# RMS-normed dilated attention, convolution and memory attention branches with output projection

A Trainium2 kernel in raw Bass for eight cores, and a series of changes to it. Each change is traced through the code, then its result is given.

For each sequence the kernel normalizes and transposes `x` into `hT`, projects it with streamed weight blocks, and runs dilated attention, convolution and memory-attention branches before an output projection. Weights pass through two stages: `convert` copies a block on the Pool queue into the DRAM scratch `ws`, and `w_issue` loads it on the SP queue into one of `NW` = 6 slots of `wp`. A dry pass collects the order of weight requests in `plan`, and `wst` counts how many entries have been converted, issued and consumed. Every operation is recorded in `Prog` with the keys it reads and writes, so a reader can wait only for writers recorded before it. Each DMA takes its semaphore in turn from its channel, and `norm_transpose` is a generator whose steps are interleaved with the first Q/K projections.

## The inputs

The reference program's inputs, by name, type and shape, before any split over the cores:

~~~text
x: float32 [16, 2048, 2048]
mem: float32 [16, 256, 2048]
norm_g: float32 [2048]
mem_norm_g: float32 [2048]
w_in: float32 [2048, 17408]
attn_q_norm: float32 [3, 128]
attn_k_norm: float32 [3, 128]
conv_w: float32 [3, 1024]
mem_w_kv: float32 [2048, 2048]
mem_q_norm: float32 [256]
mem_k_norm: float32 [256]
w_br_attn: float32 [512, 2048]
w_br_conv: float32 [1024, 2048]
w_br_mem: float32 [1024, 2048]
w_out: float32 [2048, 2048]
~~~

## The kernel

This version passes the check below. Parts that the changes do not touch are left out, as marked.

~~~python
import contextlib
import numpy as np
import ml_dtypes
import concourse.bass as bass
import concourse.mybir as mybir
from concourse.bass_utils import run_bass_kernel_spmd
F32 = mybir.dt.float32
BF16 = mybir.dt.bfloat16
AF = mybir.ActivationFunctionType
ALU = mybir.AluOpType
S = 2048
D = 2048
NKC = 16
INC = 17408
EPS = 1e-6
NW = 6
DEPTH = NW - 1
C_Q, C_K, C_V, C_ZA = 0, 1536, 3072, 4608
C_CB, C_CC, C_CV, C_CZ = 5120, 6144, 7168, 8192
C_MQ, C_MZ, C_G = 9216, 10240, 11264
DIL = (1, 4, 16)
class _Op:
    __slots__ = ("eng", "fn", "reads", "writes", "is_dma", "token", "pre", "deps", "need_sig", "idx")
class _Chan:
    def __init__(self, sems):
        self.sems = sems
        self.n = 0
def _parts(keys):
    out = []
    for k in keys:
        if isinstance(k, tuple) and k[0] == "bo" and len(k) == 2:
            out.extend(("bo", k[1], c) for c in range(4))
        else:
            out.append(k)
    return tuple(out)
class Prog:
    ENGS = ("pe", "act", "dve", "pool", "sp")
    def __init__(self, dry):
        self.dry = dry
        self.ops = []
    def op(self, eng, fn, reads=(), writes=()):
        if self.dry:
            return
        o = _Op()
        o.eng, o.fn, o.reads, o.writes, o.is_dma = eng, fn, _parts(reads), _parts(writes), False
        o.token = None
        o.pre = None
        self.ops.append(o)
    def dma(self, eng, fn, chan, reads=(), writes=()):
        if self.dry:
            return
        o = _Op()
        o.eng, o.fn, o.reads, o.writes, o.is_dma = eng, fn, _parts(reads), _parts(writes), True
        n = chan.n
        chan.n += 1
        R = len(chan.sems)
        o.token = (chan.sems[n % R], 16 * (n // R + 1))
        o.pre = (chan.sems[n % R], 16 * (n // R)) if n >= R else None
        self.ops.append(o)
    def analyze(self, eng_sems, epoch=4096):
# ... lines 61 to 100 left out
        for o in self.ops:
            if o.need_sig and not o.is_dma:
                n = cnt[o.eng]
                cnt[o.eng] += 1
                sems = eng_sems[o.eng]
                assert n // epoch < len(sems), "not enough engine semaphores"
                o.token = (sems[n // epoch], n % epoch + 1)
        return cnt
# ... lines 109 to 126 left out
def build(nseq=2, debug=False):
    nc = bass.Bass("TRN2", target_bir_lowering=False)
    def din(name, shape, dt=F32):
        return nc.dram_tensor(name, list(shape), dt, kind="ExternalInput").ap()
# ... lines 131 to 149 left out
    y = nc.dram_tensor("y", [nseq, S, D], F32, kind="ExternalOutput").ap()
    dbg = None
    if debug:
        dbg = nc.dram_tensor("dbg", [128, 36 * 2048], BF16, kind="ExternalOutput").ap()
    def dscr(name, nblk, nk):
        return nc.dram_tensor(name, [nblk, 128, nk, 128], BF16, kind="Internal").ap()
    ws = {
# ... lines 157 to 161 left out
        "out": nc.dram_tensor("ws_out", [16, 128, 4, 512], BF16, kind="Internal").ap(),
    }
    mts = nc.dram_tensor("mts", [4, 128, 16, 512], BF16, kind="Internal").ap()
# ... lines 165 to 174 left out
    with es:
        def sb(name, shape, dt):
            return es.enter_context(nc.sbuf_tensor(name, list(shape), dt))
        hT = sb("hT", [128, 16, 2048], BF16)
        bo = sb("bo", [128, 20, 2048], BF16)
        Db = sb("Db", [128, 4, 2048], BF16)
        wp = sb("wp", [128, NW, 2048], BF16)
        tmp = sb("tmp", [128, 7, 512], F32)
        ub = sb("ub", [128, 2, 514], F32)
# ... lines 184 to 195 left out
        psb = [es.enter_context(nc.psum_tensor("ps%d" % i, [128, 512], F32)) for i in range(8)]
        def sem(name):
            return es.enter_context(nc.semaphore(name))
        eng_sems = {e: [sem("s_%s_%d" % (e, i)) for i in range(6)] for e in ("pe", "act", "dve", "pool")}
        eng_sems["sp"] = []
        ch_w = _Chan([sem("c_w%d" % i) for i in range(NW)])
        ch_cv = _Chan([sem("c_cv%d" % i) for i in range(8)])
        ch_x = _Chan([sem("c_x%d" % i) for i in range(4)])
# ... lines 204 to 207 left out
        def emit_all(P, plan):
            ps_idle = list(range(8))
            def ps_alloc():
                assert ps_idle, "all psum banks live"
                return ps_idle.pop(0)
            def ps_free(i):
                assert i not in ps_idle
                ps_idle.append(i)
            def PSB(i):
                return ("ps", i)
            def T(i):
                return tmp[:, i, :]
            def TB(i):
                return tmp[:, i, :].bitcast(BF16)
            def TK(i):
                return ("tmp", i)
            def BO(j, c=None):
                return ("bo", j) if c is None else ("bo", j, c)
            def mm(out, lhsT, rhs, start, stop, reads, writes):
                P.op("pe", lambda e: e.matmul(out, lhsT, rhs, start=start, stop=stop, skip_group_check=True),
                     reads, writes)
            def act(out, in_, func, reads, writes, scale=None, bias=None, accum_out=None):
                kw = {}
                if scale is not None:
                    kw["scale"] = scale
                if bias is not None:
                    kw["bias"] = bias
                if accum_out is not None:
                    kw["accum_out"] = accum_out
                P.op("act", lambda e: e.activation(out=out, in_=in_, func=func, **kw), reads, writes)
            def tt(eng, out, in0, in1, op, reads, writes):
                P.op(eng, lambda e: e.tensor_tensor(out=out, in0=in0, in1=in1, op=op), reads, writes)
            def stt(out, in0, scalar, in1, op0, op1, reads, writes):
                P.op("dve", lambda e: e.scalar_tensor_tensor(out=out, in0=in0, scalar=scalar, in1=in1,
                                                             op0=op0, op1=op1), reads, writes)
            def ts(eng, out, in0, scalar1, op0, reads, writes):
                P.op(eng, lambda e: e.tensor_scalar(out=out, in0=in0, scalar1=scalar1, scalar2=None, op0=op0),
                     reads, writes)
            def cp(eng, out, in_, reads, writes):
                if eng == "act":
                    P.op("act", lambda e: e.activation(out=out, in_=in_, func=AF.Copy), reads, writes)
                else:
                    P.op(eng, lambda e: e.tensor_copy(out=out, in_=in_), reads, writes)
            wst = {"req": [], "issued": 0, "consumed": 0, "conv": 0, "cap": 3, "gate": []}
            CONV_AHEAD = 32
            def w_convert_upto(n):
                paced = wst["cap"] + 3 * max(0, wst["consumed"] - NW) // 2
                while wst["conv"] < min(len(plan), n, paced):
                    for (name, j) in plan[wst["conv"]]:
                        convert(name, j, wst["gate"])
                    wst["conv"] += 1
            def w_issue(n):
                desc = plan[n]
                slot = n % NW
                off = 0
                for (name, j) in desc:
                    nk = wnk[name]
                    dst = wp[:, slot, off * 128:(off + nk) * 128]
                    src = ws[name][j].rearrange("p k c -> p (k c)")
                    P.dma("sp", lambda e, dst=dst, src=src: e.dma_start(out=dst, in_=src), ch_w,
                          reads=[("ws", name, j)], writes=[("w", slot)])
                    off += nk
            def w_prefetch(limit):
                w_convert_upto(limit + CONV_AHEAD - NW)
                while wst["issued"] < min(len(plan), limit):
                    w_issue(wst["issued"])
                    wst["issued"] += 1
            def wget_group(descs, hold=0):
                descs = [tuple(d) for d in descs]
                if P.dry:
                    wst["req"].extend(descs)
                    return [(None, None)] * len(descs)
                n0 = wst["consumed"]
                assert len(descs) <= NW
                for i, d in enumerate(descs):
                    assert plan[n0 + i] == d, (n0 + i, plan[n0 + i], d)
                w_convert_upto(n0 + CONV_AHEAD)
                while wst["issued"] < min(len(plan), n0 + NW - hold):
                    w_issue(wst["issued"])
                    wst["issued"] += 1
                wst["consumed"] += len(descs)
                out = []
                for i in range(len(descs)):
                    slot = (n0 + i) % NW
                    out.append((wp[:, slot, :].rearrange("p (k c) -> p k c", c=128), ("w", slot)))
                return out
            def wget(*desc):
                return wget_group([desc])[0]
            conv_done = set()
            def convert(name, j, gate):
                if (name, j) in conv_done:
                    return
                conv_done.add((name, j))
                dst = ws[name][j]
                src = wsrc[name][j // 4, j % 4] if name == "out" else wsrc[name][j]
                P.dma("pool", lambda e: e.dma_start(out=dst, in_=src), ch_cv, reads=gate, writes=[("ws", name, j)])
            def cdma(dst, src, key):
                P.dma("sp", lambda e: e.dma_start(out=dst, in_=src, allow_slow_non_contiguous=True), ch_c, writes=[key])
            def constants():
                with nc.allow_non_contiguous_dma(reason="tiny const loads"):
                    cdma(gq[:], attn_q_norm.rearrange("g e -> e g"), "gq")
                    cdma(gk[:], attn_k_norm.rearrange("g e -> e g"), "gk")
                    cdma(m01[:], c_m01, "m01")
                    cdma(m2[:], c_m2, "m2")
                    cdma(m0[:], c_m0, "m0")
                    cdma(cw[:], conv_w.rearrange("j (c p) -> p j c", p=128), "cw")
                    cdma(gmq[:], mem_q_norm.rearrange("(e p) -> p e", p=128), "gmq")
                    cdma(gmk[:], mem_k_norm.rearrange("(e p) -> p e", p=128), "gmk")
# ... lines 316 to 318 left out
            def norm_transpose(tiles, xslots, eng, first):
                nx = len(xslots)
                xs = [bo[:, k:k + 2, :].rearrange("p a b -> p (a b)").bitcast(F32) for k in xslots]
                xk = [[BO(k), BO(k + 1)] for k in xslots]
                if first:
                    gb, gbk = bo[:, 8:10, :].rearrange("p a b -> p (a b)").bitcast(F32), [BO(8), BO(9)]
                else:
                    gb, gbk = tmp[:, 0:4, :].rearrange("p a b -> p (a b)"), [TK(k) for k in range(4)]
                hb = [Db[:, 0, :], Db[:, 1, :]]
                hbk = [[("mT", k) for k in range(4)], [("mT", k) for k in range(4, 8)]]
                nt = len(tiles)
                chan = ch_n if eng == "pool" else ch_x
                def load(i):
                    src = tiles[i][0]
                    P.dma(eng, lambda e, s3=i % nx, src=src: e.dma_start(out=xs[s3], in_=src), chan, writes=xk[i % nx])
                def gain(i):
                    gvec = tiles[i][1]
                    if i == 0 or tiles[i - 1][1] is not gvec:
                        P.dma(eng, lambda e: e.dma_start(out=gb, in_=gvec.partition_broadcast(128)), chan, writes=gbk)
                def stats(i):
                    s3, s = i % nx, i % 2
                    ssq = sml[:, s:s + 1]
                    lnv = sml[:, 2 + s:3 + s]
                    rstd = sml[:, 4 + s:5 + s]
                    act(hb[s], xs[s3], AF.Square, xk[s3], hbk[s] + [("ssq", s)], accum_out=ssq)
                    act(lnv, ssq, AF.Ln, [("ssq", s)], [("lnv", s)], scale=1.0 / D, bias=EPS)
                    act(rstd, lnv, AF.Exp, [("lnv", s)], [("rstd", s)], scale=-0.5)
                def scaled(i):
                    s3, s = i % nx, i % 2
                    rstd = sml[:, 4 + s:5 + s]
                    stt(hb[s], xs[s3], rstd, gb, ALU.mult, ALU.mult, xk[s3] + gbk + [("rstd", s)], hbk[s])
                def turned(i):
                    s = i % 2
                    dstT, col, dst_keys = tiles[i][2:5]
                    for half in range(2):
                        b_ = ps_alloc()
                        pv = psb[b_][:].bitcast(BF16)
                        for q in range(8):
                            kc = half * 8 + q
                            o_ = pv[:, q * 128:(q + 1) * 128]
                            i_ = hb[s][:, kc * 128:(kc + 1) * 128]
                            P.op("pe", lambda e, o_=o_, i_=i_: e.transpose(o_, i_, ident[:]),
                                 hbk[s] + ["ident"], [PSB(b_)])
                        dst = dstT[:, half * 8:(half + 1) * 8, col:col + 128]
                        srcp = pv.rearrange("p (q t) -> p q t", t=128)
                        cp("act" if half == 0 else "dve", dst, srcp, [], [PSB(b_)] + dst_keys[half])
                        ps_free(b_)
                def prepared(i):
                    if i:
                        gain(i)
                    stats(i)
                    scaled(i)
                    if i + nx < nt:
                        load(i + nx)
                load(0)
                gain(0)
                for i in range(1, min(nx, nt)):
                    load(i)
                yield
                if first:
                    for i in range(0, nt, 4):
                        n = min(4, nt - i)
                        for k in range(n + 2):
                            if k >= 2:
                                turned(i + k - 2)
                                yield
                            if k < n:
                                prepared(i + k)
                                yield
                    return
                for i in range(nt + 1):
                    if i >= 1:
                        turned(i - 1)
                    if i < nt:
                        prepared(i)
                    yield
            def HT(*cs):
                return [("hT", half, c) for half in range(2) for c in cs]
            def proj_fm(wv, wk, c):
                b_ = ps_alloc()
                for kc in range(NKC):
                    mm(psb[b_][:], wv[:, kc, :], hT[:, kc, c * 512:(c + 1) * 512], kc == 0, kc == NKC - 1,
                       [wk] + HT(c), [PSB(b_)])
                return b_
            def rms_a(banks, t_sq):
                sqv = TB(t_sq)
                for i, b_ in enumerate(banks):
                    act(sqv[:, i * 512:(i + 1) * 512], psb[b_][:], AF.Square, [], [PSB(b_), TK(t_sq)])
            def rms_b1(banks, t_sq):
                sqv = TB(t_sq)
                n = len(banks)
                sb_ = ps_alloc()
                for i in range(n):
                    mm(psb[sb_][:], ones[:], sqv[:, i * 512:(i + 1) * 512], i == 0, i == n - 1,
                       ["ones", TK(t_sq)], [PSB(sb_)])
                return sb_
            def rms_b2(banks, sb_, gains, outs, out_keys, ndim, t_r, view=None):
                view = view or (lambda a: a)
                act(T(t_r), psb[sb_][:], AF.Ln, [], [PSB(sb_), TK(t_r)], scale=1.0 / ndim, bias=EPS)
                ps_free(sb_)
                act(T(t_r), T(t_r), AF.Exp, [], [TK(t_r)], scale=-0.5)
                for i, b_ in enumerate(banks):
                    stt(outs[i], view(psb[b_][:]), gains[i], view(T(t_r)), ALU.mult, ALU.mult,
                        [TK(t_r)] + gains_keys, [PSB(b_)] + out_keys[i])
                    ps_free(b_)
            pend = []
            def flush_pending():
                todo = pend[:]
                del pend[:]
                for f in todo:
                    f()
            rr = {"n": 0}
            def qk_chunk(wv, wk, c, gain, dst, out_key):
                out, view = dst
                b_ = proj_fm(wv, wk, c)
                flush_pending()
                k = rr["n"] % 2
                rr["n"] += 1
                t_sq, t_r = (0, 1) if k == 0 else (5, 4)
                rms_a([b_], t_sq)
                def fin():
                    sb_ = rms_b1([b_], t_sq)
                    rms_b2([b_], sb_, [gain], [out], [out_key], 128, t_r, view)
                pend.append(fin)
            gains_keys = ["gq", "gk", "gmq", "gmk"]
            def silu_exp(zb, t):
                act(T(t), psb[zb][:], AF.Exp, [], [PSB(zb), TK(t)], scale=-1.0)
                act(T(t), T(t), AF.Ln, [], [TK(t)], bias=1.0)
                act(T(t), T(t), AF.Exp, [], [TK(t)], scale=-1.0)
            ykeys = []
            MK = [("mT", k) for k in range(4)]
            MV = [("mT", k) for k in range(4, 8)]
            def memrows(si):
                if si == 0:
                    return bo[:, 10:12, :].rearrange("p a b -> p (a b)").rearrange("p (k t) -> p k t", t=256), [BO(10), BO(11)]
                return (Db[:, 2:4, :].rearrange("p a b -> p (a b)").rearrange("p (k t) -> p k t", t=256),
                        [("mT", k) for k in range(8, 16)])
            def norms(si, xslots, eng):
                mhT, MH = memrows(si)
                tiles = [(x[si, i * 128:(i + 1) * 128, :], norm_g, hT, i * 128, [[("hT", 0, i // 4)], [("hT", 1, i // 4)]])
                         for i in range(16)]
                tiles += [(mem[si, i * 128:(i + 1) * 128, :], mem_norm_g, mhT, i * 128, [MH, MH]) for i in range(2)]
                return norm_transpose(tiles, xslots, eng, si == 0)
            for si in range(nseq):
# ... lines 463 to 465 left out
                def mem_keys(mh):
                    banks = []
                    for e in range(2):
                        wv, wk = wget(("kv", mh * 2 + e))
                        b_ = ps_alloc()
                        if not P.dry:
                            for kc in range(NKC):
                                mm(psb[b_][:, 0:256], wv[:, kc, :], mhT[:, kc, :], kc == 0, kc == NKC - 1,
                                   [wk] + MH, [PSB(b_)])
                        banks.append(b_)
# ... lines 476 to 513 left out
                def convw(j):
                    return wget_group([[("in", (cb_ + j * 128) // 128)] for cb_ in (C_CZ, C_CB, C_CC, C_CV)])
# ... lines 516 to 548 left out
                MSQ, MMQ = [("mT", 8), ("mT", 9)], [("mT", 10), ("mT", 11)]
                MP = [[("mT", 12), ("mT", 13)], [("mT", 14), ("mT", 15)]]
                def mem_q(u):
                    qb = []
                    for e in range(2):
                        qb.append(proj_fm(u["wq"][e][0], u["wq"][e][1], u["c"]))
                        act(sqt[:, e * 512:(e + 1) * 512], psb[qb[e]][:], AF.Square, [], [PSB(qb[e])] + MSQ)
                    u["qb"] = qb
                def mem_rms(u):
                    sb_ = ps_alloc()
                    for e in range(2):
                        mm(psb[sb_][:], ones[:], sqt[:, e * 512:(e + 1) * 512], e == 0, e == 1, ["ones"] + MSQ,
                           [PSB(sb_)])
                    rms_b2(u["qb"], sb_, [gmq[:, 0:1], gmq[:, 1:2]], [mqt[:, 0:512], mqt[:, 512:1024]],
                           [MMQ, MMQ], 256, 0)
                def mem_scores(u):
                    mh = u["mh"]
                    pk, pT = MP[u["n"] % 2], pts[u["n"] % 2]
                    stb = [ps_alloc(), ps_alloc()]
                    for mt in range(2):
                        for e in range(2):
                            mm(psb[stb[mt]][:], mkT[:, mh * 2 + e, mt * 128:(mt + 1) * 128],
                               mqt[:, e * 512:(e + 1) * 512], e == 0, e == 1, MK + MMQ, [PSB(stb[mt])])
                    for mt in range(2):
                        act(pT[:, mt * 512:(mt + 1) * 512], psb[stb[mt]][:], AF.Exp, [], [PSB(stb[mt])] + pk,
                            scale=256 ** -0.5)
                        ps_free(stb[mt])
                def mem_values(u):
# ... lines 577 to 580 left out
                    for mt in range(2):
                        mm(psb[dnb][:], ones[:], pT[:, mt * 512:(mt + 1) * 512], mt == 0, mt == 1, ["ones"] + pk,
                           [PSB(dnb)])
                    for e in range(2):
                        for mt in range(2):
                            mm(psb[mob[e]][:], mv[:, mt, mh * 256 + e * 128:mh * 256 + (e + 1) * 128],
                               pT[:, mt * 512:(mt + 1) * 512], mt == 0, mt == 1, MV + pk, [PSB(mob[e])])
                    act(T(1), psb[dnb][:], AF.Ln, [], [PSB(dnb), TK(1)])
                    ps_free(dnb)
                    u["mob"] = mob
                def mem_z(u):
                    u["zb"] = []
                    for e in range(2):
                        zb = proj_fm(u["wz"][e][0], u["wz"][e][1], u["c"])
                        u["zb"].append(zb)
                        act(T(2 + e), psb[zb][:], AF.Exp, [], [PSB(zb), TK(2 + e)], scale=-1.0)
                        act(T(2 + e), T(2 + e), AF.Ln, [], [TK(2 + e)], bias=1.0)
# ... lines 598 to 611 left out
                def mem_wq(mh, hold):
                    return wget_group([[("in", (C_MQ + mh * 256 + e * 128) // 128)] for e in range(2)], hold=hold)
                MEMSTEPS = (((mem_keys, 0), (mem_keys, 1)), ((mem_keys, 2), (mem_keys, 3), (mem_vals, 0)),
                            ((mem_vals, 1),))
                def qk_dst(g, which, row, c):
                    if g == 0:
                        if which:
                            return row[:, c * 512:(c + 1) * 512], None
                        v = row[:, c * 512:(c + 1) * 512].rearrange("p (r i) -> p i r", r=4)
                        return v, lambda a: a.rearrange("p (i r) -> p i r", r=4)
                    d = DIL[g]
                    v = row.rearrange("p (r i) -> p i r", r=d)[:, c * 512 // d:(c + 1) * 512 // d, :]
                    return v, lambda a: a.rearrange("p (i r) -> p i r", r=d)
                for h in range(4):
                    if si == 0 and h:
                        for f_, k_ in MEMSTEPS[h - 1]:
                            f_(k_)
                    qT = [bo[:, 12 + g, :] for g in range(3)]
                    kT = [bo[:, 15 + g, :] for g in range(3)]
                    Vt = [v_.rearrange("p (j e) -> p j e", e=128) for v_ in (bo[:, 18, :], bo[:, 19, :], Db[:, 2, :])]
                    VK = [[BO(18)], [BO(19)], [("mT", k_) for k_ in range(8, 12)]]
                    szc = Db[:, 3, :]
                    ZK = [("mT", k_) for k_ in range(12, 16)]
                    if si == 0 and h == 0:
                        wqk = wget_group([[("in", (cb_ + g * 512) // 128)] for g in range(3) for cb_ in (C_Q, C_K)],
                                         hold=NW)
                        if not P.dry:
                            nrm = norms(0, (0, 2, 4, 6), "sp")
                            next(nrm)
                            constants()
                            for i in range(4):
                                next(nrm)
                                next(nrm)
                                wst["gate"] = [("hT", 1, 0)]
                                wst["cap"] = 3 + i
                                w_prefetch(i + 1)
                            for c in range(4):
                                wst["gate"] = [("hT", 1, c)]
                                wst["cap"] = NW + (0, 1, 3, 6)[c]
                                w_convert_upto(CONV_AHEAD)
                                for i, (wv, wk) in enumerate(wqk):
                                    g, which = i // 2, i % 2
                                    qk_chunk(wv, wk, c, (gq, gk)[which][:, g:g + 1],
                                             qk_dst(g, which, (qT, kT)[which][g], c),
                                             [BO((12, 15)[which] + g)])
                                    if c == 0:
                                        w_prefetch(min(NW, i + 5))
                                    if c == 3:
                                        w_prefetch(NW + i + 1)
                                    for _ in range((1, 1, 2, 2, 1, 1)[i]):
                                        next(nrm, None)
                    for g in range(3):
                        for which, cbase, dst, gn, gkey in ((0, C_Q, qT[g], gq, "gq"), (1, C_K, kT[g], gk, "gk")):
                            if si == 0 and h == 0:
                                continue
                            wv, wk = wget(("in", (cbase + g * 512 + h * 128) // 128))
                            if P.dry:
                                continue
                            for c in range(4):
                                qk_chunk(wv, wk, c, gn[:, g:g + 1], qk_dst(g, which, dst, c),
                                         [BO((12 if which == 0 else 15) + g)])
                        wv, wk = wget(("in", (C_V + g * 512 + h * 128) // 128))
                        if P.dry:
                            continue
                        d = DIL[g]
                        nbg_ = 16 // d
                        for jg in range(4):
                            b_ = ps_alloc()
                            for jj in range(4):
# ... lines 681 to 683 left out
                                for kc in range(NKC):
                                    mm(psb[b_][:, jj * 128:(jj + 1) * 128], hT[:, kc, st:st + 127 * d + 1:d],
                                       wv[:, kc, :], jj == 0 and kc == 0, jj == 3 and kc == NKC - 1,
                                       [wk] + HT(*((jg,) if d == 1 else (jj,) if d == 4 else range(4))), [PSB(b_)])
                            flush_pending()
                            cp("act" if jg % 2 == 0 else "dve", Vt[g][:, jg * 4:(jg + 1) * 4, :],
                               psb[b_][:].rearrange("p (j e) -> p j e", e=128), [], [PSB(b_)] + VK[g])
                            ps_free(b_)
# ... lines 692 to 706 left out
                    P2K = [TK(6), "pc"]
                    def as_blocks(v):
                        return v.rearrange("p (b r i) -> p b r i", r=4, i=32)
                    def fronts2():
                        out = []
                        for i in range(4):
                            sc = [(j * 128, 128, kT[2][:, r * 128:(r + 1) * 128], qT[2][:, r * 128:(r + 1) * 128])
                                  for j, r in enumerate(range(4 * i, 4 * i + 4))]
                            out.append((sc, P2[i // 2][:, (i % 2) * 512:(i % 2) * 512 + 512], P2K[i // 2], m2[:], "m2", 2))
                        return out
                    def by_class(b, r0, n):
                        return b[:, r0 * 128:(r0 + n) * 128]
                    def by_block(b, b0, n):
                        return b.rearrange("p (r b i) -> p b r i", r=4, b=4)[:, b0:b0 + n]
                    def back2(c):
                        vals, sums = [], []
                        for half in range(2):
                            pv3 = P2[half].rearrange("p (r q) -> p r q", q=128)[:, :, c * 32:(c + 1) * 32]
                            for j in range(8):
                                r = half * 8 + j
                                pos = slice(r % 4 * 128 + r // 4, (r % 4 + 1) * 128, 4)
                                vals.append((lambda b, pos=pos: b[:, pos], Vt[2][:, r, :], pv3[:, j, :], P2K[half]))
                                sums.append((lambda b, pos=pos: b[:, pos], pv3[:, j, :], P2K[half]))
                        return vals, sums, 2
                    def job0(c, p_, pv_, key):
                        b0 = 4 * c + 2 * p_
                        K = lambda b: kT[0][:, b * 128:(b + 1) * 128]
                        Q = lambda b, n: by_block(qT[0][:, c * 512:(c + 1) * 512], b - 4 * c, n)
                        B = lambda b, n: lambda a: by_block(a, b, n)
                        sc, vals = [], []
                        o0 = 2 * p_
                        pb = pv_.rearrange("p (b r i) -> p b r i", b=4, r=4)
                        if b0 >= 1:
                            sc.append((0, 128, K(b0 - 1), Q(b0, 1)))
                            vals.append((B(o0, 1), Vt[0][:, b0 - 1, :], pb[:, 0:1], key))
                        sc.append((128, 256, K(b0), Q(b0, 2)))
                        sc.append((384, 128, K(b0 + 1), Q(b0 + 1, 1)))
                        vals.append((B(o0, 2), Vt[0][:, b0, :], pb[:, 1:3], key))
                        vals.append((B(o0 + 1, 1), Vt[0][:, b0 + 1, :], pb[:, 3:4], key))
                        sums = [(B(o0, 2), pb[:, 1:4:2], key)]
                        if b0 >= 1:
                            sums.append((B(o0, 2), pb[:, 0:3:2], key))
                        else:
                            sums.append((B(o0 + 1, 1), pb[:, 2:3], key))
                        return sc, (vals, sums, 0)
                    def job1(c, p_, pv_, key):
                        sc, vals = [], []
                        for qi in range(2):
                            r = 2 * p_ + qi
                            qa = qT[1][:, r * 512 + c * 128:r * 512 + (c + 1) * 128]
                            for w_, kb in ((0, c - 1), (1, c)):
                                if kb < 0:
                                    continue
                                col = (2 * qi + w_) * 128
                                sc.append((col, 128, kT[1][:, r * 512 + kb * 128:r * 512 + (kb + 1) * 128], qa))
                                vals.append((lambda a, r=r: by_class(a, r, 1), Vt[1][:, r * 4 + kb, :],
                                             pv_[:, col:col + 128], key))
                        p4 = pv_.rearrange("p (a b q) -> p a b q", a=2, b=2)
                        sums = [(lambda a: by_class(a, 2 * p_, 2).rearrange("p (a q) -> p a q", a=2), p4[:, :, w_, :], key)
                                for w_ in ((0, 1) if c else (1,))]
                        return sc, (vals, sums, 1)
                    fronts, backs = [], []
                    for f_ in fronts2():
                        fronts.append(f_)
                        backs.append(None)
                    for c in range(4):
                        for kind in range(4):
                            slot_ = (0, 5, 1)[len(fronts) % 3]
                            pv_ = TB(slot_)[:, 0:512]
                            sc, bk = (job0 if kind < 2 else job1)(c, kind % 2, pv_, TK(slot_))
                            fronts.append((sc, pv_, TK(slot_), *((m0[:], "m0", 0) if kind < 2 else (m01[:], "m01", 1))))
                            if kind == 3:
                                backs.append((c, [bk, back2(c)], False, True))
                            else:
                                backs.append((c, [bk], kind == 0, False))
                    cstate = {}
                    def job_front(idx):
                        sc, pv_, key, mask, mkey, g_ = fronts[idx]
                        sb_ = ps_alloc()
                        for ti, (o_, n_, ka, qa) in enumerate(sc):
                            o4 = psb[sb_][:, o_:o_ + n_]
                            mm(as_blocks(o4) if g_ == 0 else o4, ka, qa, ti == 0, ti == len(sc) - 1,
                               [BO(12 + g_), BO(15 + g_)], [PSB(sb_)])
                        act(pv_, psb[sb_][:], AF.Exp, [], [PSB(sb_), key], scale=128 ** -0.5)
                        ps_free(sb_)
                        tt("dve", pv_, pv_, mask, ALU.mult, [mkey], [key])
                    def job_back(idx):
                        if backs[idx] is None:
                            return
                        c, parts, opens, closes = backs[idx]
                        if opens:
                            cstate[c] = (ps_alloc(), ps_alloc())
                        numb, denb = cstate[c]
                        for pi, (vals, sums, g_) in enumerate(parts):
                            first, last = opens and pi == 0, closes and pi == len(parts) - 1
                            for i, (pos, va, rhs, key) in enumerate(vals):
                                mm(pos(psb[numb][:]), va, rhs, first and i == 0, last and i == len(vals) - 1,
                                   [key] + VK[g_], [PSB(numb)])
                            for i, (pos, rhs, key) in enumerate(sums):
                                mm(pos(psb[denb][:]), ones[:], rhs, first and i == 0, last and i == len(sums) - 1,
                                   [key, "ones"], [PSB(denb)])
                        if closes:
# ... lines 809 to 818 left out
                    NJ = len(fronts)
                    def attention():
                        for idx in range(NJ + 2):
                            if idx < NJ:
                                job_front(idx)
                            if idx >= 2:
                                job_back(idx - 2)
                            yield
                    steps = attention()
                    for j in (2 * h, 2 * h + 1):
                        wc = convw(j)
                        if j == 7:
                            wqs = mem_wq(0, 4)
                        for n_, _ in enumerate(conv_block(j, wc)):
                            next(steps, None)
                            if j == 7 and n_ == 10:
                                prev = {"n": 0, "mh": 0, "c": 0, "wq": wqs}
                                mem_q(prev)
                            elif j == 7 and n_ == 12:
                                mem_rms(prev)
                            elif j == 7 and n_ == 14:
                                mem_scores(prev)
                    for _ in steps:
                        pass
                nun = 1
                for mh in range(4):
                    if mh:
                        wqs = mem_wq(mh, 2)
                    wzs = wget_group([[("in", (C_MZ + mh * 256 + e * 128) // 128)] for e in range(2)],
                                     hold=4 if mh else 2)
                    if P.dry:
                        continue
# ... lines 851 to 867 left out
                if debug and si == 0 and not P.dry:
                    P.dma("sp", lambda e: e.dma_start(out=dbg[:, 0:16 * 2048], in_=hT[:].rearrange("p a b -> p (a b)")),
                          ch_st, reads=HT(0, 1, 2, 3), writes=["dbg0"])
                    P.dma("sp", lambda e: e.dma_start(out=dbg[:, 16 * 2048:36 * 2048],
# ... lines 872 to 875 left out
                def mt_store(dc, c):
                    r = (dc * 4 + c) % 16
                    P.dma("sp", lambda e, r=r, c=c, dc=dc: e.dma_start(out=mts[c][:, dc, :], in_=mT[:, r, :]),
                          ch_m, reads=[("mT", r)], writes=[("mts", c)])
                def mt_load(c):
                    P.dma("sp", lambda e, c=c: e.dma_start(out=bo[:, 0:16, c * 512:(c + 1) * 512], in_=mts[c]),
                          ch_m, reads=[("mts", c)], writes=[BO(j, c) for j in range(16)])
# ... lines 883 to 925 left out
                def xload(n):
                    nbk, t = groups[n]
                    P.dma("sp", lambda e, xs_=4 + n % 3, rows=slice(t * 128, (t + 1) * 128),
                          cols=slice(nbk * 512, (nbk + 1) * 512), si=si: e.dma_start(out=T(xs_), in_=x[si, rows, cols]),
                          ch_x, writes=[TK(4 + n % 3)])
# ... lines 931 to 936 left out
                EDGES = [(0, 1)] + [(t,) for t in range(2, 13)] + [(13, 14, 15)]
# ... lines 938 to 973 left out
        P = Prog(dry=False)
# ... lines 975 to 978 left out
            def _(e):
                P.emit("pe", e)
            @block.scalar
            def _(e):
                P.emit("act", e)
            @block.vector
            def _(e):
                P.emit("dve", e)
            @block.gpsimd
            def _(e):
                P.emit("pool", e)
            @block.sync
            def _(e):
                P.emit("sp", e)
# ... lines 993 to 1009 left out
_WNAMES = ("norm_g", "mem_norm_g", "w_in", "attn_q_norm", "attn_k_norm", "conv_w", "mem_w_kv",
           "mem_q_norm", "mem_k_norm", "w_br_attn", "w_br_conv", "w_br_mem", "w_out")
def kernel(**inputs):
# ... lines 1013 to 1015 left out
    B = x.shape[0]
# ... lines 1017 to 1029 left out
~~~

## The check

Each version is built for the chip and then run in the instruction-level simulator with its race detector on. The run must end, and the outputs must be finite and agree with the reference within bounds. A version can fail by a data race (a PSUM bank conflict among them), a semaphore race, a deadlock, NaN or inf, wrong values, a read of memory that it has not written, or a refusal by the build. The simulator fills memory that was never written with NaN and refuses most reads of bytes that still belong to an earlier tile.

## Change 1, to the kernel above

~~~diff
--- before.py
+++ after.py
@@ -248,7 +248,7 @@
                     P.op("act", lambda e: e.activation(out=out, in_=in_, func=AF.Copy), reads, writes)
                 else:
                     P.op(eng, lambda e: e.tensor_copy(out=out, in_=in_), reads, writes)
-            wst = {"req": [], "issued": 0, "consumed": 0, "conv": 0, "cap": 3, "gate": []}
+            wst = {"req": [], "issued": 0, "consumed": 0, "conv": 0, "cap": NW, "gate": []}
             CONV_AHEAD = 32
             def w_convert_upto(n):
                 paced = wst["cap"] + 3 * max(0, wst["consumed"] - NW) // 2
~~~

The change raises the initial value of `wst["cap"]` from 3 to `NW`, so the first `w_convert_upto` may record up to `NW` weight conversions while `wst["gate"]` is empty. Two things are to be checked: whether every `w_issue` load is recorded after the `convert` that writes its `("ws", name, j)`, and whether each reuse of a `ch_cv` semaphore waits for the DMA that used it before.

The `wget_group` call for the six Q/K blocks has `n0` 0 and `hold=NW`. `w_convert_upto(32)` sees `paced` = 6 and records conversions 0 to 5; the issue limit 0 + 6 - 6 records no load. In the loop with `wst["cap"] = 3 + i`, `wst["conv"]` already stands at 6, and `w_prefetch(i + 1)` loads entries 0 to 3. At `c == 0` the limit ends at 6; at `c == 3` cap and limit are both 12. Afterwards `paced` is 12 + `3 * (n0 - 6) // 2`, never below the limit `n0` + 6. Each load therefore follows its writer. Entries 3 to 5 lose only the read of `("hT", 1, 0)`, which the copy from `wsrc` does not touch.

`ch_cv` has eight semaphores, and conversions still come in plan order, so DMA n keeps `sems[n % R]`. The six early ones use six different semaphores. The first reuse, n = 8, carries `o.pre` = (`sems[0]`, 16), the full count, which the Trainium skill ("DMA: Bandwidth & Descriptors") gives as the sign that all data has landed.

Verdict: it passes the check.

Result: the version passed the check.

## Change 2, on top of change 1

~~~diff
--- before.py
+++ after.py
@@ -363,34 +363,22 @@
                         srcp = pv.rearrange("p (q t) -> p q t", t=128)
                         cp("act" if half == 0 else "dve", dst, srcp, [], [PSB(b_)] + dst_keys[half])
                         ps_free(b_)
-                def prepared(i):
-                    if i:
-                        gain(i)
-                    stats(i)
-                    scaled(i)
-                    if i + nx < nt:
-                        load(i + nx)
-                load(0)
                 gain(0)
-                for i in range(1, min(nx, nt)):
+                for i in range(min(nx, nt)):
                     load(i)
                 yield
-                if first:
-                    for i in range(0, nt, 4):
-                        n = min(4, nt - i)
-                        for k in range(n + 2):
-                            if k >= 2:
-                                turned(i + k - 2)
-                                yield
-                            if k < n:
-                                prepared(i + k)
-                                yield
-                    return
                 for i in range(nt + 1):
                     if i >= 1:
                         turned(i - 1)
+                    if first:
+                        yield
                     if i < nt:
-                        prepared(i)
+                        if i:
+                            gain(i)
+                        stats(i)
+                        scaled(i)
+                        if i + nx < nt:
+                            load(i + nx)
                     yield
             def HT(*cs):
                 return [("hT", half, c) for half in range(2) for c in cs]
@@ -642,12 +630,11 @@
                             for i in range(4):
                                 next(nrm)
                                 next(nrm)
-                                wst["gate"] = [("hT", 1, 0)]
-                                wst["cap"] = 3 + i
                                 w_prefetch(i + 1)
+                            next(nrm)
                             for c in range(4):
                                 wst["gate"] = [("hT", 1, c)]
-                                wst["cap"] = NW + (0, 1, 3, 6)[c]
+                                wst["cap"] = NW + 1 + 3 * c
                                 w_convert_upto(CONV_AHEAD)
                                 for i, (wv, wk) in enumerate(wqk):
                                     g, which = i // 2, i % 2
@@ -658,7 +645,9 @@
                                         w_prefetch(min(NW, i + 5))
                                     if c == 3:
                                         w_prefetch(NW + i + 1)
-                                    for _ in range((1, 1, 2, 2, 1, 1)[i]):
+                                    if 0 < i < 5:
+                                        next(nrm, None)
+                                    if i < 4:
                                         next(nrm, None)
                     for g in range(3):
                         for which, cbase, dst, gn, gkey in ((0, C_Q, qT[g], gq, "gq"), (1, C_K, kT[g], gk, "gk")):
~~~

The change replaces the groups of four tiles in `norm_transpose` with one alternating loop, and resets the `next(nrm)` counts, the gates and `wst["cap"]` around it. Two things are to be checked: whether `turned` is recorded for all four tiles of chunk `c` before `qk_chunk` reads that chunk of `hT`, and whether `wst["conv"]` covers every plan entry that `w_prefetch` issues.

With `first` true, the first `next` records the gain and four loads. After that, call 2k + 2 records `turned(k - 1)` and call 2k + 3 records `stats(k)`, `scaled(k)` and `load(k + 4)`, as far as those tiles exist. The caller makes 1 + 8 + 1 = 10 calls before the `c` loop, and call 10 is `turned(3)`. Each pass makes eight more: four from `0 < i < 5`, four from `i < 4`. Passes 0, 1 and 2 thus end at calls 18, 26 and 34, which record `turned(7)`, `turned(11)` and `turned(15)`. Tile i fills columns from `i * 128`, so chunk `c` is tiles 4c to 4c + 3 and is complete before its pass reads it. `turned(17)` is call 38, inside the pass `c == 3`.

The version it starts from sets `"cap": NW`, so six entries are converted by the opening `wget_group`, and the loop of four issues only four. The caps then are 7, 10, 13 and 16; the limits are 6 at `c == 0` and 12 at `c == 3`. Later `paced` is 16 + `3 * (n0 - 6) // 2`, above `n0` + 6. No load precedes its conversion.

Verdict: it passes the check.

Result: the version passed the check.

## Change 3, to the kernel above

~~~diff
--- before.py
+++ after.py
@@ -647,7 +647,7 @@
                                 w_prefetch(i + 1)
                             for c in range(4):
                                 wst["gate"] = [("hT", 1, c)]
-                                wst["cap"] = NW + (0, 1, 3, 6)[c]
+                                wst["cap"] = NW + (0, 1, 3, 5)[c]
                                 w_convert_upto(CONV_AHEAD)
                                 for i, (wv, wk) in enumerate(wqk):
                                     g, which = i // 2, i % 2
~~~

The change lowers the last entry of the tuple added to `NW` for `wst["cap"]` from 6 to 5, which applies in the pass with `c == 3`. Two things are to be checked: whether every plan entry issued by `w_prefetch(NW + i + 1)` has its `convert` recorded before its load, and whether each load into a `wp` slot is recorded after the last matmul reading that slot's previous weights.

`wst["consumed"]` is 6 throughout the `c` loop, because the opening `wget_group` took six entries. The term `3 * max(0, wst["consumed"] - NW) // 2` is therefore 0, and at `c == 3` `paced` equals the cap, 6 + 5 = 11. `w_convert_upto(CONV_AHEAD)` stops with entries 0 to 10 recorded.

`w_prefetch(NW + i + 1)` has limits 7 to 12. At i = 5 the limit is 12; its own `w_convert_upto` is again held at 11, and `w_issue(11)` is recorded. After six Q/K, three V and one `C_ZA` requests, `plan[11]` is the `C_CB` block of `convw(0)`, `("in", 40)`. Its `convert` is recorded only when `n0` is 7 and `paced` reaches 12. The load has no earlier writer to wait for. That same call issues entry 12, also unconverted, but entry 11 is loaded first.

Entry `NW` + i goes into slot i, and `proj_fm` inside `qk_chunk` records that slot's last matmuls just before the prefetch, so slot reuse is in order. The slot nevertheless receives scratch bytes nothing has written.

Verdict: it produces NaN or inf.

Result: the version produced NaN or inf.

~~~text
NonfiniteError: ws_in has 262144 nan elements, 100%
~~~

## Change 4, on top of change 2

~~~diff
--- before.py
+++ after.py
@@ -773,8 +773,7 @@
                         sc, pv_, key, mask, mkey, g_ = fronts[idx]
                         sb_ = ps_alloc()
                         for ti, (o_, n_, ka, qa) in enumerate(sc):
-                            o4 = psb[sb_][:, o_:o_ + n_]
-                            mm(as_blocks(o4) if g_ == 0 else o4, ka, qa, ti == 0, ti == len(sc) - 1,
+                            mm(psb[sb_][:, o_:o_ + n_], ka, qa, ti == 0, ti == len(sc) - 1,
                                [BO(12 + g_), BO(15 + g_)], [PSB(sb_)])
                         act(pv_, psb[sb_][:], AF.Exp, [], [PSB(sb_), key], scale=128 ** -0.5)
                         ps_free(sb_)
~~~

The change makes `job_front` pass the plain slice of `psb[sb_]` as the matmul output for every `g_`, where `g_ == 0` used the `as_blocks` view. Two things are to be checked: whether `matmul` accepts a two-dimensional output beside the four-dimensional `by_block` operand, and whether score columns for `g_ == 0` keep the order that `m0` and the `pb` view in `job0` assume.

For `g_ == 0` the moving operand is `by_block` over a 512-column chunk, of shape [128, n, 4, 32]. The outputs in `sc` are 128 columns wide for n = 1 and 256 for n = 2, and 1·4·32 = 128 and 2·4·32 = 256. The Trainium skill ("SBUF — State Buffer") describes an operand as one start address with its own step and count pairs, in a layout of up to four dimensions. The plain slice and the three free dimensions of `by_block` both fit, and their column counts agree, so the encoding lets the two stand side by side.

`as_blocks` rearranges `"p (b r i) -> p b r i"`: it splits the columns and permutes nothing. Its element (b, r, i) is column 128b + 32r + i, which is also the position of that element when the plain slice is walked in order. `by_block` still delivers b, then r, then i. Each score therefore lands in the same column of `psb[sb_]`, the Exp copies columns one to one into `pv_`, and `m0`, applied column by column, and `pb`, split as `(b r i)`, meet the same queries as before.

Verdict: it passes the check.

Result: the version passed the check.

## Change 5, on top of change 2

~~~diff
--- before.py
+++ after.py
@@ -720,7 +720,7 @@
                     def job0(c, p_, pv_, key):
                         b0 = 4 * c + 2 * p_
                         K = lambda b: kT[0][:, b * 128:(b + 1) * 128]
-                        Q = lambda b, n: by_block(qT[0][:, c * 512:(c + 1) * 512], b - 4 * c, n)
+                        Q = lambda b, n: qT[0][:, b * 128:(b + n) * 128]
                         B = lambda b, n: lambda a: by_block(a, b, n)
                         sc, vals = [], []
                         o0 = 2 * p_
~~~

The change makes `Q` in `job0` return a contiguous column slice of `qT[0]` in place of the `by_block` view of its chunk. Two things are to be checked: whether the columns `Q` selects hold the queries of block `b` in the layout that `qk_dst` gives `qT[0]`, and whether the shape of `Q` is one that `matmul` accepts beside the `as_blocks` output in `job_front`.

`qk_dst` for `g == 0` and Q views each 512-column chunk as `"p (r i) -> p i r"` with r = 4, so token 4i + r of the chunk is stored at column 128r + i. Block β of the chunk, tokens 128β to 128β + 127, is therefore spread over four runs of 32 columns, which `by_block` gathers. The new slice takes columns 128β to 128β + 127, the single class r = β: tokens 4k + β for k = 0 to 127, drawn from all four blocks.

The `as_blocks` output puts column k = 32r + i where `pb`, and `B` on the output side, expect token 128β + 4i + r. It now holds the score of token 128r + 4i + β. The two agree only for r = β, so 96 of every 128 queries get another query's scores. For block 0, k = 32 stands for token 1 and holds token 128.

`Q` has 128n columns and the `as_blocks` output n·4·32, the same count; the Trainium skill ("SBUF — State Buffer") gives each operand its own step and count pairs, so the matmul is formed. The weights stay finite but belong to the wrong queries.

Verdict: it gives wrong values.

Result: the version gave wrong values.

~~~text
output 0 (16, 2048, 2048): relative error 2.252e-02 (under 2e-2 is asked for); farthest at (11, 3, 1751): 0.5653717517852783 for 1.2598587274551392
~~~
